# A change to a kernel

A Trainium2 kernel in Tile. Each change is traced through the code before it is run; then its result is given, and at the end why.

## The inputs

From the reference program:

~~~python
D_MODEL = 1024
BATCH = 1
SEQ = 1024
DEPTH = 1
CHUNK = 64
Q_BLOCK = 128
MAX_STREAM_OFFSET = 65536
LRU_WIDTH = D_MODEL
LRU_BLOCKS = 8
CONV_WIDTH = 4
LRU_C = 8.0
ATTN_HEADS = 8
ATTN_HEAD_DIM = D_MODEL // (2 * ATTN_HEADS)
ATTN_V_DIM = 2 * ATTN_HEAD_DIM
ATTN_QK_WIDTH = ATTN_HEADS * 2 * ATTN_HEAD_DIM
ATTN_WIDTH = ATTN_HEADS * ATTN_V_DIM
ROPE_THETA = 500000.0
ROT_DIMS = ATTN_HEAD_DIM // 4
MEM_TOKENS = 256
MEM_HEADS = 4
MEM_HEAD_DIM = 128
MEM_WIDTH = MEM_HEADS * MEM_HEAD_DIM
N_GROUPS = 4
EXPERTS_PER_GROUP = 8
N_EXPERTS = N_GROUPS * EXPERTS_PER_GROUP
TOP_K = 2
EXPERT_FF = 512
EXPERT_BLOCK = 128
IN_WIDTHS = (LRU_WIDTH, LRU_WIDTH, ATTN_QK_WIDTH, ATTN_QK_WIDTH, ATTN_WIDTH, D_MODEL, D_MODEL)
EPS = 1e-6
NEG_INF = -1e30
kernel_name = "hybrid_rglru_diffattn_hiermoe_block"
~~~

## The kernel

This version passes the check below. Parts that the changes do not touch are left out, as marked.

~~~python
import math
from contextlib import ExitStack
import numpy as np
import concourse.bass as bass
import concourse.tile as tile
from concourse import mybir
from concourse._compat import with_exitstack
from concourse.masks import make_identity
F32 = mybir.dt.float32
F32R = mybir.dt.float32r
BF = mybir.dt.bfloat16
I32 = mybir.dt.int32
AF = mybir.ActivationFunctionType
OP = mybir.AluOpType
AX = mybir.AxisListType
PSUM = bass.MemoryType.PSUM
T = 1024
D = 1024
P = 128
NB = T // P
NH = 8
NE = 32
MT = 256
CAP = 96
EPS = 1e-6
NEG = -1e30
INV_FREQ = [math.exp(float(np.float32(-math.log(500000.0)) * np.float32(i) / np.float32(8))) for i in range(8)]
LAMBDA_INIT = 0.2
C_NMIX, C_NMEM = 0, 8
C_CW = 16
C_CB, C_BA, C_BX, C_LAM = 48, 56, 64, 72
C_QN, C_KN, C_SUB, C_CQ, C_CK, C_BR = 80, 81, 82, 83, 84, 85
NVEC = 86
R_GC, R_GS, R_L = 0, 64, 128
NROW = 384
class Weights:
    def __init__(self, nc, tc, pool, pieces):
        self.nc, self.tc, self.pool, self.pieces = nc, tc, pool, pieces
        self.raw, self.hl, self.h_ins, self.dma = {}, {}, [], []
        self.flying = 0
        self.loaded = self.split = self.used = 0
        self.load_ahead, self.split_ahead = 2, 2
        self.anchor, self.want, self.last, self.floor = None, False, None, None
    def after(self, ins, to, sync=False):
        self.tc.add_manual_dep(
            ins.ins, to.ins.name,
            mybir.DependencyInfo(mybir.DependencyClass.Sync if sync else mybir.DependencyClass.NoSync,
                                 mybir.DependencyReason.DATA),
            reason="bound the run-ahead of the weight stream")
    def load(self):
        while self.loaded < min(len(self.pieces), self.split + self.load_ahead):
            i = self.loaded
            t = self.pool.tile([P, 1024], F32, tag="s", name=f"wraw{i}")
# ... lines 54 to 71 left out
    def split_one(self):
        nc, i = self.nc, self.split
        if i >= self.loaded:
            self.load_ahead = max(self.load_ahead, 1)
            self.load()
        raw = self.raw.pop(i)
        h = self.pool.tile([P, 1024], F32R, tag="s", name=f"wh{i}")
        l = self.pool.tile([P, 1024], F32R, tag="s", name=f"wl{i}")
        ins = nc.scalar.activation(h, raw, AF.Copy)
        if self.anchor is not None:
            self.after(ins, self.anchor)
        self.h_ins.append(ins)
        nc.vector.tensor_sub(l, raw, h.bitcast(F32))
        self.hl[i] = (h, l)
        self.split += 1
        self.load()
    def prefetch(self, n):
        self.floor, self.load_ahead = self.last, n
        self.load()
    def seen(self, ins):
        self.last = ins
        if self.want:
            self.anchor, self.want = ins, False
    def tick(self, n=100):
        self.load()
        for _ in range(n):
            if self.split < min(len(self.pieces), self.used + self.split_ahead):
                self.split_one()
    def take(self, n=1):
        while self.split < self.used + n:
            self.split_one()
        r = [self.hl.pop(self.used + j) for j in range(n)]
        self.used += n
        self.want = True
        return r
@with_exitstack
def block_kernel(ctx, tc, a):
    nc = tc.nc
    NS = 51
    cp = ctx.enter_context(tc.tile_pool(name="cp", bufs=1))
    S = ctx.enter_context(tc.tile_pool(name="S", bufs=NS))
    sm = ctx.enter_context(tc.tile_pool(name="sm", bufs=4))
    GB = 0
    pb1 = ctx.enter_context(tc.tile_pool(name="pb1", bufs=4 - GB, space=PSUM))
    if GB:
        pbg = ctx.enter_context(tc.tile_pool(name="pbg", bufs=GB, space=PSUM))
    pb2 = ctx.enter_context(tc.tile_pool(name="pb2", bufs=2, space=PSUM))
    dp = ctx.enter_context(tc.tile_pool(name="dp", bufs=1, space=bass.MemoryType.DRAM))
    V, A, G, E = nc.vector, nc.scalar, nc.gpsimd, nc.tensor
    def slot(name, dt=F32, shape=(P, 1024)):
        return S.tile(list(shape), dt, tag="s", name=name)
    def bank(name, dt=F32, shape=(P, 512)):
        return pb1.tile(list(shape), dt, tag="b1", name=name)
    def bank2(name, dt=F32, shape=(P, 1024)):
        return pb2.tile(list(shape), dt, tag="b2", name=name)
    def f(x):
        return x.bitcast(F32)
    def mm3(out, lh, ll, rh, rl, start, stop):
        W.seen(E.matmul(out, lh, rh, start=start, stop=False))
        E.matmul(out, lh, rl, start=False, stop=False)
        E.matmul(out, ll, rh, start=False, stop=stop)
# ... lines 133 to 135 left out
    for kind, i in order:
        src = wqk if kind == "qk" else wv
# ... lines 138 to 141 left out
    EARLY = [1, 4]
    for c in EARLY:
        pieces += [wcm[c], wcm[8 + c]]
    LSEQ = ("I00 I01 I02 G00 X00 G01 I10 I11 X01 G10 X02 I20 X03 I12 G11 G20 X10 I21 I22 X11 X12 G21 "
            "X13 I30 X20 I31 I32 X21 G30 X22 G31 X23 I40 X30 I41 X31 I42 G40 X32 mr G41 X33 I50 X40 "
            "I51 X41 I52 G50 X42 G51 X43 I60 X50 I61 X51 I62 G60 X52 mk G61 X53 I70 X60 I71 X61 s2 "
            "I72 G70 X62 G71 mv o X70 X71 X63 X72 mt X73 ").split()
    for op in LSEQ:
        if op[0] == "I" and op[2] == "0" and int(op[1]) not in EARLY:
# ... lines 151 to 166 left out
    W = Weights(nc, tc, S, pieces)
    x_t = []
    for tb in range(NB):
# ... lines 170 to 173 left out
            W.load()
    vec = cp.tile([P, NVEC], F32, name="vec")
    nc.gpsimd.dma_start(vec, a["vec"])
    rowt = slot("row")
    row = rowt[:, 0:NROW]
    nc.gpsimd.dma_start(row, a["row"].to_broadcast([P, NROW]))
    posi = cp.tile([P, NB], I32, name="posi")
    nc.gpsimd.dma_start(posi, a["pos"])
    ident = cp.tile([P, P], F32, name="ident")
    make_identity(nc, ident)
    negh = cp.tile([P, 16], F32, name="negh")
    G.memset(negh, -0.5)
    ebase = cp.tile([P, 8], F32, name="ebase")
    G.memset(ebase, math.e)
    ones1 = cp.tile([P, 1], F32, name="ones1")
    G.memset(ones1, 1.0)
    def rstd_of(ss, n, cnt, name):
        t = sm.tile([P, 16], F32, tag="rs0", name=name + "m")
        r = sm.tile([P, 16], F32, tag="rs1", name=name + "r")
        G.tensor_scalar(t[:, :n], ss, 1.0 / cnt, EPS, op0=OP.mult, op1=OP.add)
        G.tensor_tensor(r[:, :n], t[:, :n], negh[:, :n], op=OP.pow)
        return r
    def sumsq(src, name, junk=None):
        junk = slot(name + "j", BF) if junk is None else junk
        ss = sm.tile([P, 16], F32, tag="ss", name=name + "s")
        A.activation(junk, src, AF.Square, accum_out=ss[:, 0:1])
        return ss
    def norm_rows(src, dst, name):
        ss = sumsq(src, name)
        r = rstd_of(ss[:, 0:1], 1, D, name)
        V.tensor_scalar(dst, src, r[:, 0:1], None, op0=OP.mult)
    def transposed(srcs, gain, dst_h, dst_l, name, nk=8):
        n = len(srcs) * P
        for k in range(nk):
            ps = bank(f"{name}p{k}")
            for j, s in enumerate(srcs):
                E.transpose(ps[:, j * P:(j + 1) * P], s[:, k * P:(k + 1) * P], ident)
            h, l = dst_h(k), dst_l(k)
            A.activation(h, ps[:, :n], AF.Copy, scale=gain[:, k:k + 1])
            V.scalar_tensor_tensor(l, ps[:, :n], gain[:, k:k + 1], f(h), op0=OP.mult, op1=OP.subtract)
    for tb in range(4):
        norm_rows(x_t[tb], x_t[tb], f"n1_{tb}")
# ... lines 216 to 220 left out
    for tb in range(4, 8):
        norm_rows(x_t[tb], x_t[tb], f"n1_{tb}")
    def second_half():
        transposed(x_t[4:8], gmix, lambda k: hH[k][:, 512:], lambda k: hL[k][:, 512:], "t1b")
# ... lines 225 to 227 left out
    for _ in range(5):
# ... lines 229 to 239 left out
    MAGIC = 12582912.0
    V.tensor_scalar(kk, ang, 1.0 / (2 * math.pi), MAGIC, op0=OP.mult, op1=OP.add)
    V.tensor_scalar(kk, kk, MAGIC, None, op0=OP.subtract)
# ... lines 243 to 250 left out
    V.tensor_tensor(ab, ab, ang, op=OP.max)
# ... lines 252 to 254 left out
    for src, dst, off in ((cs, ropeC, R_GC), (sn, ropeS, R_GS)):
# ... lines 256 to 266 left out
    neglam = cp.tile([P, 1], F32, name="neglam")
    V.tensor_sub(lam2[:, 4:5], lam2[:, 3:4], lam2[:, 2:3])
    V.tensor_scalar(neglam, lam2[:, 4:5], -LAMBDA_INIT, None, op0=OP.add)
    gq = cp.tile([P, 2], F32, name="gq")
# ... lines 271 to 274 left out
    gsub = cp.tile([P, 1], F32, name="gsub")
    V.tensor_scalar(gsub, vec[:, C_SUB:C_SUB + 1], 1.0 - LAMBDA_INIT, None, op0=OP.mult)
    qk_d = [dp.tile([2, P, T], F32, name=f"qk_d{h}") for h in range(NH)]
    v_d = [dp.tile([2, P, 2, 512], F32, name=f"v_d{i}") for i in range(NH // 2)]
    def split(src, h, l):
        A.activation(h, src, AF.Copy)
        V.tensor_tensor(l, src, f(h), op=OP.subtract)
    def tm_proj(w, qr, name):
        ps = bank2(name, F32, (P, 2, 512))
        for j in range(2):
            c = slice((2 * qr + j) * P, (2 * qr + j) * P + P)
            for k in range(8):
                wh, wl = (x[:, (k % 2) * 512:(k % 2) * 512 + 512] for x in w[k // 2])
                mm3(ps[:, j, :], hH[k][:, c], hL[k][:, c], wh, wl, k == 0, k == 7)
            W.tick(1)
        return ps
    def qk_steps(u):
        w = W.take(4)
        out = None
        for qr in range(4):
# ... lines 295 to 299 left out
            ss = sm.tile([P, 16], F32, tag="ss", name=f"ssq{u}_{qr}")
# ... lines 301 to 341 left out
    def run(gen):
        for _ in gen:
            pass
    W.split_ahead = 4
# ... lines 346 to 351 left out
    NL = 0
    for kind, i in order[1:len(order) - NL]:
        run(qk_steps(i) if kind == "qk" else v_steps(i))
    W.split_ahead = 2
    tg_d = dp.tile([16, P, T], F32, name="tg_d")
    def cm_unit(w, xh, xl, ps_halves):
        wh, wl = w
        for half in range(2):
            c = slice(half * 512, half * 512 + 512)
            for k in range(8):
                kc = slice(k * P, k * P + P)
                mm3(ps_halves[half], wh[:, kc], wl[:, kc], xh[k][:, c], xl[k][:, c], k == 0, k == 7)
    lin_d = dp.tile([2 * len(EARLY), P, T], F32, name="lin_d")
    FG = 4
    def proj_steps(j, fn, scale, dst):
        w = W.take(1)[0]
        t = slot(f"tg{j}")
        for half in range(2):
            ps = pbg.tile([P, 512], F32, tag="bg", name=f"pga{j}_{half}") if GB else bank(f"pga{j}_{half}")
# ... lines 371 to 381 left out
    oT_d = dp.tile([NH, P, T], F32, name="oT_d")
# ... lines 383 to 406 left out
    CUTS = {1: [256], 2: [256], 3: [384], 4: [512], 5: [512, 256], 6: [512, 256], 7: [512, 384], 8: [512, 512]}
    wtile, wT, po = {}, {}, {}
    st_p = {}
    def scores(h, qb):
        nk = qb + 1
        n = nk * P
        st = sm.tile([P, 6], F32, tag="st", name=f"st{h}_{qb}")
        mx, ls, rl = st[:, 0:2], st[:, 2:4], st[:, 4:6]
        pp, pss = [], []
        pt = slot(f"p{h}_{qb}", F32, (P, 2, 512)) if nk <= 4 else None
# ... lines 417 to 438 left out
    def combine(h, qb):
        pp, ls, rl = st_p.pop((h, qb))
        n = (qb + 1) * P
        V.reciprocal(rl, ls)
        V.tensor_scalar(rl[:, 1:2], rl[:, 1:2], neglam, None, op0=OP.mult)
        G.tensor_scalar(pp[1][:, :n], pp[1][:, :n], rl[:, 1:2], 0.0, op0=OP.mult, op1=OP.add)
        V.scalar_tensor_tensor(pp[0][:, :n], pp[0][:, :n], rl[:, 0:1], pp[1][:, :n], op0=OP.mult, op1=OP.add)
        wtile[h, qb] = pp[0]
# ... lines 447 to 469 left out
    def pv(h, g):
        if g % 2 == 0:
            po[h, g // 2] = bank(f"po{h}_{g // 2}")
        out = po[h, g // 2][:, (g % 2) * 256:(g % 2) * 256 + 256]
        vh, vl = v_hl[h]
        tiles = wT.pop((h, g))
        for kb in range(2 * g + 2):
            th, tl = tiles[kb // 2]
            mm3(out, vh[:, kb, :], vl[:, kb, :], th[:, kb % 2, :], tl[:, kb % 2, :], kb == 0, kb == 2 * g + 1)
    nrm = {}
    def norm1(h, half):
        ps = po.pop((h, half))
        t = slot(f"o{h}_{half}", F32, (P, 2, 512))
        o, sq = t[:, 0], t[:, 1]
        A.activation(o, ps, AF.Copy)
        A.activation(sq, ps, AF.Square)
        nrm[h, half] = (o, sq)
    def norm2(h, half):
        o, sq = nrm[h, half]
        pss = bank(f"pss{h}_{half}")
        for j in range(4):
            E.matmul(pss[:, j:j + 1], sq[:, j * P:(j + 1) * P], ones1, start=True, stop=True)
        ss = sm.tile([P, 16], F32, tag="ss", name=f"sso{h}_{half}")
        V.tensor_copy(ss[:, 0:4], pss[:, 0:4])
        r = rstd_of(ss[:, 0:4], 4, 128, f"ro{h}_{half}")
        nrm[h, half] = (o, r)
    def norm3(h, half):
        o, r = nrm.pop((h, half))
        pr = bank(f"pr{h}_{half}")
        for j in range(4):
            E.transpose(pr[:, j * P:(j + 1) * P], r[:, j:j + 1].to_broadcast([P, P]), ident)
        V.scalar_tensor_tensor(o, o, gsub, pr, op0=OP.mult, op1=OP.mult)
        nc.scalar.dma_start(oT_d[h][:, half * 512:half * 512 + 512], o)
    def filler():
        for kind, i in order[len(order) - NL:]:
            yield from qk_steps(i) if kind == "qk" else v_steps(i)
        for j in range(16):
            yield from proj_steps(j, AF.Tanh, 0.5, tg_d[j])
        for j in range(2 * len(EARLY)):
            yield from proj_steps(16 + j, AF.Copy, 1.0, lin_d[j])
# ... lines 510 to 512 left out
    def feed(us):
        quota[0] += us
        while quota[0] > 0 and alive[0]:
            try:
                quota[0] -= next(stream)
            except StopIteration:
                alive[0] = False
    later = []
    def after(n, fn, *args):
        later.append([n, fn, args])
    def advance():
        now = [x for x in later if x[0] <= 0]
        later[:] = [x for x in later if x[0] > 0]
        for x in later:
            x[0] -= 1
        for _, fn, args in now:
            fn(*args)
    def post_T(h, g):
        w_transpose(h, g)
        after(PL, post_pv, h, g)
    def post_pv(h, g):
        pv(h, g)
        if g == 3:
            v_hl.pop(h)
        if g % 2 == 1:
            norm1(h, g // 2)
            after(N2, norm2, h, g // 2)
            after(N2 + 1, norm3, h, g // 2)
    TL, PL, N2 = (0, 1, 1)
    FEEDS = [2.5] + [1.7] * 2 + [1.3] * 5
    FEEDS = FEEDS if isinstance(FEEDS, list) else [FEEDS] * 8
    FQ = [1.2, 1.0, 1.0, 1.0, 1.0, 1.0, 1.0, 1.0]
    FV = [3, 3, 2.5, 4.5, 0.5, 2.5, 2.5, 2.5, 1.3, 2.5, 2.5, 2.5, 3.7, 2.5, 2.5, 1.3,
# ... lines 546 to 552 left out
    HL = (1, 3, 5, 5, 6, 7)
# ... lines 554 to 573 left out
    lv = cp.tile([P, 5, 8], F32, name="lv")
# ... lines 575 to 578 left out
    V.tensor_tensor(t1, t0, lam, op=OP.min)
    V.tensor_scalar(t0, t0, 0.0, None, op0=OP.max)
    G.tensor_tensor(t2_, ebase[:, 0:8], t1, op=OP.pow)
    V.tensor_scalar(t3, t2_, 2.0, None, op0=OP.add)
    V.reciprocal(t3, t3)
    V.tensor_tensor(t3, t3, t2_, op=OP.mult)
    V.tensor_tensor(t4, t3, t3, op=OP.mult)
    V.memset(t5, 1.0 / 19.0)
    for n in range(17, 0, -2):
        V.tensor_tensor(t5, t5, t4, op=OP.mult)
        V.tensor_scalar(t5, t5, 1.0 / n, None, op0=OP.add)
    V.tensor_tensor(t5, t5, t3, op=OP.mult)
    V.scalar_tensor_tensor(t5, t5, 2.0, t0, op0=OP.mult, op1=OP.add)
# ... lines 592 to 596 left out
    def memory_rows():
        memT = [[slot(f"mT{i}{p}", F32R, (P, 4, MT)) for i in range(2)] for p in range(2)]
        mrow = []
        for i in range(2):
            t = slot(f"mem{i}")
            nc.sync.dma_start(t, a["mem"][i * P:(i + 1) * P, :])
            norm_rows(t, t, f"nm{i}")
            mrow.append(t)
        transposed(mrow, vec[:, C_NMEM:C_NMEM + 8], lambda k: memT[0][k // 4][:, k % 4, :],
                   lambda k: memT[1][k // 4][:, k % 4, :], "tm")
        return memT
    K1 = math.sqrt(2.0 / math.pi)
    zr, lru = [], {}
    def lru_proj(c, i, name):
        if c in EARLY:
            t = slot(name)
            nc.sync.dma_start(t, lin_d[2 * EARLY.index(c) + i])
            return t
        ps = bank2(name)
        cm_unit(W.take()[0], hH, hL, [ps[:, 0:512], ps[:, 512:]])
        return ps
    def lru_in(c):
        ps = lru_proj(c, 0, f"pin{c}")
        xc = slot(f"xc{c}")
        cw = lambda j: vec[:, C_CW + j * 8 + c:C_CW + j * 8 + c + 1]
        A.activation(xc, ps, AF.Identity, bias=vec[:, C_CB + c:C_CB + c + 1], scale=cw(3))
# ... lines 623 to 635 left out
    def lru_gate(c):
        ps = lru_proj(c, 1, f"pgt{c}")
        gl = slot(f"gl{c}")
        A.activation(gl, ps, AF.Square)
        G.tensor_scalar(gl, gl, 0.044715, 1.0, op0=OP.mult, op1=OP.add)
        zr.append(gl)
        W.tick()
        yield
        V.tensor_tensor(gl, gl, ps, op=OP.mult)
        A.activation(gl, gl, AF.Tanh, scale=K1)
        V.scalar_tensor_tensor(gl, gl, 1.0, ps, op0=OP.add, op1=OP.mult)
        yield
# ... lines 648 to 659 left out
        at, q = slot(f"a{c}"), slot(f"q{c}")
        A.activation(at, tr, AF.Exp, bias=lv[:, 0, c:c + 1], scale=lv[:, 0, c:c + 1])
        A.activation(tr, tr, AF.Tanh, bias=lv[:, 1, c:c + 1], scale=lv[:, 1, c:c + 1])
        A.activation(q, at, AF.Square)
        V.scalar_tensor_tensor(tr, q, 1.0, tr, op0=OP.add, op1=OP.mult)
        A.activation(tr, tr, AF.Sqrt, scale=0.25, bias=lv[:, 4, c:c + 1])
        V.scalar_tensor_tensor(ti, ti, 1.0, xc, op0=OP.add, op1=OP.mult)
        yield
        V.tensor_tensor(ti, ti, tr, op=OP.mult)
        V.tensor_tensor_scan(q, at, ti, 0.0, op0=OP.mult, op1=OP.add)
        yield
        V.scalar_tensor_tensor(zr[c], zr[c], 0.5, q, op0=OP.mult, op1=OP.mult)
        yield
    def memory_keys():
        w = W.take(4)
        ktm = slot("ktm", F32, (P, 2, 512))
        for i in range(2):
# ... lines 677 to 684 left out
            ss = sm.tile([P, 16], F32, tag="ss", name=f"ssm{i}")
# ... lines 686 to 717 left out
    OS = 2
# ... lines 719 to 735 left out
    W.split_ahead = 4
# ... lines 737 to 753 left out
    for j in range(8):
# ... lines 755 to 757 left out
        ps = bank2(f"pya{j}")
        cm_unit(w, oH, oL, [ps[:, 0:512], ps[:, 512:]])
        W.tick()
        V.scalar_tensor_tensor(t, t, 1.0, ps, op0=OP.add, op1=OP.mult)
        ma.append(t)
    del oH, oL
    zH, zL = [], []
    for c in range(8):
        zH.append(slot(f"zH{c}", F32R))
        zL.append(slot(f"zL{c}", F32R))
        split(zr[c], zH[c], zL[c])
    del zr
    mH, mL = [], []
    for j in range(8):
# ... lines 772 to 774 left out
        ps = bank2(f"pyr{j}")
        cm_unit(w, zH, zL, [ps[:, 0:512], ps[:, 512:]])
        V.scalar_tensor_tensor(tr, tr, 1.0, ps, op0=OP.add, op1=OP.mult)
        V.tensor_tensor(m, m, tr, op=OP.add)
        mH.append(slot(f"mH{j}", F32R))
        mL.append(slot(f"mL{j}", F32R))
        A.activation(mH[j], m, AF.Copy, scale=0.5)
        V.scalar_tensor_tensor(mL[j], m, 0.5, f(mH[j]), op0=OP.mult, op1=OP.subtract)
        W.tick()
        ma[j] = None
    del zH, zL, m
    HN = 2
    h3_d = dp.tile([T, D], F32, name="h3_d")
    gffn, gncx = slot("gffn"), slot("gncx")
    nc.sync.dma_start(gncx, a["ncx"].to_broadcast([P, D]))
    nc.sync.dma_start(gffn, a["nffn"].to_broadcast([P, D]))
    gcq = cp.tile([P, 1], F32, name="gcq")
    V.tensor_scalar(gcq, vec[:, C_CQ:C_CQ + 1], 128.0 ** -0.5, None, op0=OP.mult)
    wr = slot("wr", F32, (P, 8, 36))
    wrs = slot("wrs", F32R, (P, 8, 72))
    nc.sync.dma_start(wr, a["w_r"])
    A.activation(wrs[:, :, 0:36], wr, AF.Copy)
    V.tensor_tensor(wrs[:, :, 36:72], wr, f(wrs[:, :, 0:36]), op=OP.subtract)
    def row_norm(src, gain, name):
        t = slot(f"t{name}")
        ss = sumsq(src, name, t)
        r = rstd_of(ss[:, 0:1], 1, D, name)
        V.scalar_tensor_tensor(t, src, r[:, 0:1], gain, op0=OP.mult, op1=OP.mult)
        return t
    def pair_T(src, kp, name):
        ps = bank(name, F32, (P, 2, 256))
        for kk_ in range(2):
            k = 2 * kp + kk_
            for j in range(2):
                E.transpose(ps[:, kk_, j * P:(j + 1) * P], src[j][:, k * P:(k + 1) * P], ident)
        t = slot(name + "s", F32R, (P, 2, 2, 256))
        split(ps, t[:, 0], t[:, 1])
        return t
    hc, cq, cqT, cqr, pe_, om, h3 = {}, {}, {}, {}, {}, {}, {}
    def st_A(g):
        xn = [row_norm(x1[tb], gncx, f"n2_{tb}") for tb in (2 * g, 2 * g + 1)]
        hc[g] = [pair_T(xn, kp, f"phc{g}_{kp}") for kp in range(4)]
    def st_P(tb):
        ps = bank(f"pcq{tb}")
        c = slice((tb % 2) * P, (tb % 2) * P + P)
        for k in range(8):
# ... lines 821 to 824 left out
        qt = slot(f"cq{tb}", F32, (P, 2, 512))
        A.activation(qt[:, 0], ps, AF.Copy)
        A.activation(qt[:, 1], ps, AF.Square)
        ss = sm.tile([P, 16], F32, tag="ss", name=f"ssc{tb}")
        V.tensor_reduce(ss[:, 0:4], qt[:, 1].rearrange("p (h d) -> p h d", h=4), axis=AX.X, op=OP.add)
        cqr[tb] = rstd_of(ss[:, 0:4], 4, 128, f"rc{tb}")
        cq[tb] = qt
        if tb % 2 == 1:
            del hc[tb // 2]
    def st_T(tb):
        qt = cq.pop(tb)
        pt = bank(f"pcqT{tb}")
        for hh in range(4):
            E.transpose(pt[:, hh * P:(hh + 1) * P], qt[:, 0, hh * P:(hh + 1) * P], ident)
        qT = slot(f"cqT{tb}", F32R, (P, 2, 512))
        A.activation(qT[:, 0], pt, AF.Copy, scale=gcq)
        V.scalar_tensor_tensor(qT[:, 1], pt, gcq, f(qT[:, 0]), op0=OP.mult, op1=OP.subtract)
        cqT[tb] = qT
    def st_S(tb):
# ... lines 844 to 848 left out
        mx = sm.tile([P, 8], F32, tag="mmx", name=f"mmx{tb}")
        V.tensor_reduce(mx[:, 0:4], pS, axis=AX.X, op=OP.max, negate=True)
        V.tensor_tensor(mx[:, 4:8], mx[:, 0:4], r[:, 0:4], op=OP.mult)
        ls = sm.tile([P, 8], F32, tag="mls", name=f"mls{tb}")
# ... lines 853 to 860 left out
    def st_O(g, heads):
        for hh in heads:
            ps = bank(f"ppT{g}_{hh}", F32, (P, 2, 256))
            for kb in range(2):
                for j in range(2):
                    E.transpose(ps[:, kb, j * P:(j + 1) * P], pe_[2 * g + j][:, hh, kb * P:(kb + 1) * P], ident)
            t = slot(f"pT{g}_{hh}", F32R, (P, 2, 2, 256))
            split(ps, t[:, 0], t[:, 1])
            pmT[g, hh] = t
        pe_done[g] = pe_done.get(g, 0) + len(heads)
        if pe_done[g] == 4:
            del pe_[2 * g], pe_[2 * g + 1]
    def st_M(g, hp):
        ps = bank(f"pmo{g}_{hp}", F32, (P, 2, 256))
        for i in range(2):
            hh = 2 * hp + i
            t = pmT.pop((g, hh))
            vc = slice(hh * P, hh * P + P)
            for kb in range(2):
                mm3(ps[:, i, :], mvH[:, kb, vc], mvL[:, kb, vc], t[:, 0, kb, :], t[:, 1, kb, :], kb == 0, kb == 1)
        t = slot(f"om{g}_{hp}", F32R, (P, 2, 2, 256))
        split(ps, t[:, 0], t[:, 1])
        om.setdefault(g, {})[hp] = t
    def st_C(tb):
        if tb >= NB - HN:
            ps = [bank(f"pco{tb}_{hf}") for hf in range(2)]
        else:
            both = bank2(f"pco{tb}")
# ... lines 889 to 893 left out
                t = om[tb // 2][hh // 2]
                mm3(ps[hf], t[:, 0, hh % 2, c], t[:, 1, hh % 2, c], wco[hh][0][:, oc], wco[hh][1][:, oc],
                    hh == 0, hh == 3)
        W.tick()
        return ps if tb >= NB - HN else [both]
    def st_N(tb, ps):
        x, t = x1[tb], slot(f"n3_{tb}")
        ss = sm.tile([P, 16], F32, tag="ss", name=f"n3_{tb}s")
        n = len(ps)
        parts = [slice(i * D // n, (i + 1) * D // n) for i in range(n)]
        for i, c in enumerate(parts):
            V.tensor_tensor(x[:, c], x[:, c], ps[i], op=OP.add)
            A.activation(t[:, c], x[:, c], AF.Square, accum_out=ss[:, i:i + 1])
        nc.scalar.dma_start(a["out"][tb * P:(tb + 1) * P, :], x)
        if n == 2:
            m, r = (sm.tile([P, 16], F32, tag=f"rs{i}", name=f"n3_{tb}r{i}") for i in range(2))
            G.tensor_scalar(ss[:, 0:1], ss[:, 0:1], 1.0, D * EPS, op0=OP.mult, op1=OP.add)
            G.tensor_scalar(m[:, 0:1], ss[:, 1:2], ss[:, 0:1], 1.0 / D, op0=OP.add, op1=OP.mult)
            G.tensor_tensor(r[:, 0:1], m[:, 0:1], negh[:, 0:1], op=OP.pow)
        else:
            r = rstd_of(ss[:, 0:1], 1, D, f"n3_{tb}")
        for c in parts:
            V.scalar_tensor_tensor(t[:, c], x[:, c], r[:, 0:1], gffn[:, c], op0=OP.mult, op1=OP.mult)
        h3[tb] = t
        nc.scalar.dma_start(h3_d[tb * P:(tb + 1) * P, :], t)
        x1[tb] = None
    h3T, lgT = {}, {}
    def st_R(tb):
        src = h3.pop(tb)
        c = slice((tb % 2) * P, (tb % 2) * P + P)
        for kq in range(2):
            ps = bank(f"ph3T{tb}_{kq}", F32, (P, 4, P))
            for kk_ in range(4):
                k = 4 * kq + kk_
                E.transpose(ps[:, kk_, :], src[:, k * P:(k + 1) * P], ident)
            if tb % 2 == 0:
                h3T[tb // 2, kq] = [slot(f"h3T{tb}_{kq}_{i}", F32R, (P, 4, 256)) for i in range(2)]
            t = h3T[tb // 2, kq]
            split(ps, t[0][:, :, c], t[1][:, :, c])
    def st_L(g):
        pl = bank(f"plog{g}", F32, (P, 256))[0:72]
        for k in range(8):
            t = h3T[g, k // 4]
            for i in range(2):
                W.last = E.matmul(pl, wrs[:, k, :], t[i][:, k % 4, :], start=k + i == 0, stop=k + i == 8)
            if k % 4 == 3:
                del h3T[g, k // 4]
        lgT[g] = slot(f"lgT{g}", F32, (P, 256))[0:72]
        A.activation(lgT[g], pl, AF.Identity, bias=vec[0:72, C_BR:C_BR + 1])
    def st_l(g):
        src = lgT.pop(g)
        pt = bank(f"plgT{g}", F32, (P, 2, 36))
        for j in range(2):
            W.last = E.matmul(pt[:, j, :], src[:, j * P:(j + 1) * P], id2, start=True, stop=True)
        V.tensor_copy(lg[:, 2 * g:2 * g + 2, :], pt)
    rpool = {}
    def rt(name, *shape, dt=F32):
        n = math.prod(shape)
        if dt not in rpool or rpool[dt][1] + n > 1024:
            rpool[dt] = [slot(name, dt), 0]
        t, o = rpool[dt]
        rpool[dt][1] = o + n
        v = t[:, o:o + n]
        if len(shape) > 1:
            names = "abcd"[:len(shape)]
            v = v.rearrange(f"p ({' '.join(names)}) -> p {' '.join(names)}", **dict(zip(names, shape)))
        return v
    im99 = rt("im99", 8)
    G.iota(im99, pattern=[[1, 8]], base=-99, channel_multiplier=0, allow_small_or_imprecise_dtypes=True)
    slots = rt("slots", CAP)
    G.iota(slots, pattern=[[1, CAP]], base=0, channel_multiplier=0, allow_small_or_imprecise_dtypes=True)
    dcode = rt("dcode", 2, NB)
    G.iota(dcode, pattern=[[0, 2], [P, NB]], base=-2 * T, channel_multiplier=1, allow_small_or_imprecise_dtypes=True)
    jp = slot("jp")[:, 0:P]
    G.iota(jp, pattern=[[1, 128]], base=0, channel_multiplier=-1, allow_small_or_imprecise_dtypes=True)
    tri = cp.tile([P, 128], BF, name="tri")
    V.tensor_scalar(tri, jp, 0.0, None, op0=OP.is_gt)
    del jp
    onesb = cp.tile([P, 128], BF, name="onesb")
    V.memset(onesb, 1.0)
    ohf = rt("ohf", 2, NB, 32)
    mb = cp.tile([P, NB, 32], BF, name="mb")
    lgf = rt("lg", NB * 36)
    lg = lgf.rearrange("p (a b) -> p a b", a=NB)
    rk, ew, ewl = rt("rk", 2, NB), rt("ew", 2, NB), rt("ewl", 2, NB)
    ewh = sm.tile([P, 2, NB], F32R, name="ewh", bufs=1)
    id2 = rt("id2", 36)[0:72]
    V.tensor_tensor(id2, ident[0:72, 0:36], ident[0:72, 36:72], op=OP.add)
    coded = []
    def st_route(b0, n2):
        bs = slice(b0, b0 + n2)
        tmp = slot(f"route{b0}")
        off = [0]
        def tt(*shape):
            n = math.prod(shape)
            v = tmp[:, off[0]:off[0] + n]
            off[0] += n
            names = "abcd"[:len(shape)]
            return v.rearrange(f"p ({' '.join(names)}) -> p {' '.join(names)}", **dict(zip(names, shape)))
        def b3(ap, n):
            return ap[:, :, None].to_broadcast([P, n2, n])
        def first_hot(v, mxv, n):
            e, mn = tt(n2, n), tt(n2)
            iv = im99[:, None, 0:n].to_broadcast([P, n2, n])
            V.tensor_tensor(e, v, b3(mxv, n), op=OP.is_equal)
            V.tensor_tensor(e, e, iv, op=OP.mult)
            V.tensor_reduce(mn, e, axis=AX.X, op=OP.min)
            V.tensor_tensor(e, iv, b3(mn, n), op=OP.is_equal)
            return e
        gm, gd, sg, gval = tt(n2), tt(n2, 4), tt(n2), tt(n2)
        gl_ = lg[:, bs, 0:4]
        V.tensor_reduce(gm, gl_, axis=AX.X, op=OP.max)
        V.tensor_tensor(gd, gl_, b3(gm, 4), op=OP.subtract)
        A.activation(gd, gd, AF.Exp)
        ohg = first_hot(gl_, gm, 4)
        sel, el = tt(n2, 4, 8), tt(n2, 8)
        V.tensor_tensor(sel, lg[:, bs, 4:36].rearrange("p t (g e) -> p t g e", g=4),
                        ohg[:, :, :, None].to_broadcast([P, n2, 4, 8]), op=OP.mult)
        V.tensor_reduce(el, sel.rearrange("p t g e -> p t e g"), axis=AX.X, op=OP.add)
        m1, m2, dn = tt(n2), tt(n2), tt(n2)
        V.tensor_reduce(m1, el, axis=AX.X, op=OP.max)
        oh1 = first_hot(el, m1, 8)
        V.scalar_tensor_tensor(el, oh1, NEG, el, op0=OP.mult, op1=OP.add)
        V.tensor_reduce(m2, el, axis=AX.X, op=OP.max)
        oh2 = first_hot(el, m2, 8)
        for k, o in enumerate((oh1, oh2)):
            V.tensor_tensor(ohf[:, k, bs].rearrange("p t (g e) -> p t g e", g=4),
                            ohg[:, :, :, None].to_broadcast([P, n2, 4, 8]),
                            o[:, :, None, :].to_broadcast([P, n2, 4, 8]), op=OP.mult)
        V.tensor_tensor(mb[:, bs], ohf[:, 0, bs], ohf[:, 1, bs], op=OP.add)
        yield
        prk = bank(f"prk{b0}", F32, (P, n2, 32))
        for t in range(b0):
            E.matmul(prk, onesb, mb[:, t:t + 1, :].to_broadcast([P, n2, 32]), start=t == 0, stop=False)
        E.matmul(prk, tri, mb[:, bs], start=b0 == 0, stop=False)
        for t in range(n2 - 1):
            E.matmul(prk[:, t + 1:, :], onesb, mb[:, b0 + t:b0 + t + 1, :].to_broadcast([P, n2 - 1 - t, 32]),
                     start=False, stop=t == n2 - 2)
        V.tensor_reduce(sg, gd, axis=AX.X, op=OP.add)
        V.reciprocal(gval, sg)
        V.tensor_tensor(m2, m2, m1, op=OP.subtract)
        A.activation(m2, m2, AF.Exp)
        V.tensor_scalar(dn, m2, 1.0, None, op0=OP.add)
        V.reciprocal(dn, dn)
        V.tensor_tensor(ew[:, 0, bs], dn, gval, op=OP.mult)
        V.tensor_tensor(ew[:, 1, bs], ew[:, 0, bs], m2, op=OP.mult)
        V.tensor_copy(ewh[:, :, bs], ew[:, :, bs])
        V.tensor_tensor(ewl[:, :, bs], ew[:, :, bs], f(ewh[:, :, bs]), op=OP.subtract)
        va = rt(f"vals{b0}", 2, n2, 3, 32, dt=F32R)
        oh = rt(f"ohs{b0}", 2, n2, CAP, dt=F32R)
        def value(i, c):
            V.tensor_tensor(va[:, :, :, i, :], ohf[:, :, bs], c[:, :, bs, None].to_broadcast([P, 2, n2, 32]),
                            op=OP.mult)
        value(0, dcode)
        rtmp = tt(2, n2, 32)
        for k in range(2):
            V.tensor_tensor(rtmp[:, k], ohf[:, k, bs], prk, op=OP.mult)
        V.tensor_reduce(rk[:, :, bs], rtmp, axis=AX.X, op=OP.add)
        for k in range(2):
            V.tensor_tensor(oh[:, k], slots[:, None, :].to_broadcast([P, n2, CAP]),
                            rk[:, k, bs, None].to_broadcast([P, n2, CAP]), op=OP.is_equal)
        value(1, f(ewh))
        value(2, ewl)
        coded.append([(oh[:, k, t, :], va[:, k, t]) for k in range(2) for t in range(n2)])
        yield
    AS = [3,7]
    x1 = []
    for tb in range(NB):
        t = slot(f"x1_{tb}")
        nc.sync.dma_start(t, a["x"][tb * P:(tb + 1) * P, :])
        x1.append(t)
    for hf in range(2):
        w = W.take(4)
        for tb in range(NB):
            ps = bank(f"pwo{hf}_{tb}")
            c = slice(tb * P, tb * P + P)
            for k in range(8):
                kc = slice((k % 2) * 512, (k % 2) * 512 + 512)
                mm3(ps, mH[k][:, c], mL[k][:, c], w[k // 2][0][:, kc], w[k // 2][1][:, kc], k == 0, k == 7)
            oc = slice(hf * 512, hf * 512 + 512)
            V.tensor_tensor(x1[tb][:, oc], x1[tb][:, oc], ps, op=OP.add)
            W.tick()
            if hf == 1 and tb in AS:
                st_A(AS.index(tb))
    del mH, mL, w
    wcq, wco = W.take(4), None
    NG_ = NB // 2
    PF = 12,20,28,36,41
    SEQ = ("P0 T0 P1 T1 S0 S1 P2 P3 O00 O01 O02 T2 O03 T3 M00 M01 C0 A2 S2 S3 N0 C1 N1 P4 O10 O11 P5 "
           "O12 O13 T5 M10 M11 T4 A3 S5 R0 C2 R1 L0 S4 l0 r0 C3 N2 N3 P6 O20 O21 P7 T6 O22 O23 M21 f0 "
           "f1 T7 S6 M20 q0 R2 S7 R3 O30 L1 C4 O32 N4 l1 r1 R4 O33 O31 C5 N5 f2 M31 M30 f3 C6 N6 R5 "
           "L2 C7 N7 R6 f4 l2 R7 q1 L3 l3 r2 q2 ")
    done = set()
    routes = [st_route(0, 2), st_route(2, 2), st_route(4, 4)]
    pco = {}
    for op in SEQ.split():
        kind, n = op[0], int(op[1])
        if kind == "P":
            st_P(n)
            if n == NB - 1:
                wcq = None
        elif kind == "T":
            st_T(n)
        elif kind == "S":
            st_S(n)
        elif kind == "A":
            st_A(n)
        elif kind == "O":
            st_O(n, (int(op[2]),))
        elif kind == "M":
            st_M(n, int(op[2]))
        elif kind == "C":
            if wco is None:
                wco = W.take(4)
                W.split_ahead = 0
            pco[n] = st_C(n)
            if n % 2 == 1 and n - 1 in done or n % 2 == 0 and n + 1 in done:
                del om[n // 2]
            done.add(n)
        elif kind == "N":
            st_N(n, pco.pop(n))
        elif kind == "R":
            st_R(n)
        elif kind == "L":
            st_L(n)
        elif kind == "l":
            st_l(n)
        elif kind == "w":
            for _ in range(n):
                W.split_one()
        elif kind == "f":
            W.prefetch(PF[n])
        else:
            last = W.last
            next(routes[n])
    del wco, gffn, gncx, mkH, mkL, mvH, mvL, om, pco
    def b3(ap, n):
        return ap[:, :, None].to_broadcast([P, NB, n])
    pTi, pTw = bank("pTi", F32, (P, 32))[0:CAP], bank("pTw", F32, (P, 2, 32))[0:CAP]
    todo = [(x, w) for g in coded[:-1] for w in (0, 1) for x in g] + [(x, w) for w in (0, 1) for x in coded[-1]]
    for n, ((o, v), w) in enumerate(todo):
        W.last = E.matmul(pTw if w else pTi, o, v[:, 1:3, :] if w else v[:, 0, :], start=n in (0, len(coded[0])),
                          stop=n in (len(todo) - 1, len(todo) - 1 - len(coded[-1])))
        if n == 0:
            W.after(W.last, last)
    del coded
    def table(code, parts, w_, ix):
        V.tensor_scalar(ix, code, 2.0 * T, None, op0=OP.add)
        V.tensor_copy(w_, parts[:, 0])
        V.tensor_tensor(w_, w_, parts[:, 1], op=OP.add)
    wts = cp.tile([P, 32], F32, name="wts")[0:CAP]
    idx = cp.tile([P, 32], I32, name="idx")[0:CAP]
    table(pTi, pTw, wts, idx)
    xe = slot("xe")[0:CAP]
    G.memset(xe, 0.0)
    def gather(xe, tok):
        G.indirect_dma_start(out=xe, out_offset=None, in_=h3_d[:, :],
                             in_offset=bass.IndirectOffsetOnAxis(ap=tok, axis=0),
                             bounds_check=T - 1, oob_is_err=False)
    def ex_prep(n, xe):
        xh, xl = slot(f"xeh{n}", F32R, (P, 8, P))[:, :, 0:CAP], slot(f"xel{n}", F32R, (P, 8, P))[:, :, 0:CAP]
        for hf in range(2):
            ps = bank(f"pxe{n}_{hf}", F32, (P, 4, P))[:, :, 0:CAP]
            for k in range(4):
                kk_ = hf * 4 + k
                W.after(E.transpose(ps[:, k, :], xe[:, kk_ * P:(kk_ + 1) * P], ident[0:CAP, 0:CAP]), W.last)
            with tc.high_priority(offset=300):
                split(ps, xh[:, hf * 4:hf * 4 + 4, :], xl[:, hf * 4:hf * 4 + 4, :])
        return xh, xl
    def ex_gu(n, x, take, mid):
        pgu = bank2(f"pgu{n}")[0:CAP]
        for k in range(8):
            wh, wl = take()
# ... lines 1167 to 1169 left out
            mid(k)
        th = slot(f"th{n}", F32, (P, 512))[0:CAP]
        with tc.high_priority(offset=300):
            A.activation(th, pgu[:, 0:512], AF.Silu)
            V.tensor_tensor(th, th, pgu[:, 512:], op=OP.mult)
        return th
    def ex_at(n, th):
        pa = bank(f"pa{n}", F32, (P, 4, P))[:, :, 0:CAP]
        for k in range(4):
            E.transpose(pa[:, k, :], th[:, k * P:(k + 1) * P], ident[0:CAP, 0:CAP])
        ah = slot(f"ah{n}", F32R, (P, 2, 4, P))[:, :, :, 0:CAP]
        with tc.high_priority(offset=300):
            split(pa, ah[:, 0], ah[:, 1])
        return ah
    def ex_down(n, ah, take, wcol, dest, mid=lambda k: None):
        py = [bank(f"py{n}_{hf}")[0:CAP] for hf in range(2)]
# ... lines 1186 to 1195 left out
        G.indirect_dma_start(out=a["out"][:, :], out_offset=bass.IndirectOffsetOnAxis(ap=dest, axis=0),
                             in_=y, in_offset=None, bounds_check=T - 1, oob_is_err=False, compute_op=OP.add)
    def take_static():
        r = W.take()[0]
        W.tick()
        return r
    W.flying = 4
    W.split_ahead, W.load_ahead = 3,37
    gather(xe, idx[:, 0:1])
    nblk, xend, xst, one32 = (lgf[:, i * 32:(i + 1) * 32] for i in range(4))
    nmi = cp.tile([P, 1], I32, name="nmi")
# ... lines 1207 to 1212 left out
        V.tensor_scalar(nblk, pcn, float(CAP), None, op0=OP.is_gt)
# ... lines 1214 to 1216 left out
        V.tensor_tensor_scan(xend, one32, nblk, 0.0, op0=OP.mult, op1=OP.add)
        V.tensor_tensor(xst, xend, nblk, op=OP.subtract)
        V.tensor_copy(nmi, xend[:, 31:32])
    for _ in range(4):
# ... lines 1221 to 1224 left out
    LK = 2
    def last_at(k):
        if k == LK:
            ahs.append(ex_at(str(NE - 1), ths.pop(0)))
    for e in range(NE + 1):
        def mid(k):
            if k == 2 and e > 0:
                ahs.append(ex_at(str(e - 1), ths.pop(0)))
            if k == 4 and e + 1 < NE:
                xs_.append(ex_prep(str(e + 1), xe))
                if e + 2 < NE:
                    gather(xe, idx[:, e + 2:e + 3])
# ... lines 1237 to 1246 left out
    ebi = cp.tile([P, 1], I32, name="ebi")
    V.memset(bno, 0.0)
    n_more = nc.values_load(nmi[0:1, 0:1], min_val=0, max_val=2 * T // CAP)
    with tc.For_i(0, n_more, 1):
        ohe, tmp = rt("ohe", 32), rt("otmp", 32)
        V.tensor_scalar(tmp, xst, bno, None, op0=OP.is_le)
        V.scalar_tensor_tensor(ohe, xend, bno, tmp, op0=OP.is_gt, op1=OP.mult)
        V.tensor_tensor(tmp, ohe, xst, op=OP.mult)
# ... lines 1255 to 1260 left out
        V.tensor_scalar(bno, bno, 1.0, None, op0=OP.add)
# ... lines 1262 to 1264 left out
        V.tensor_reduce(mt, pr_, axis=AX.X, op=OP.add)
# ... lines 1266 to 1272 left out
        pt = bank("pTabx", F32, (P, 4))[0:CAP]
# ... lines 1274 to 1279 left out
        idxx = cp.tile([P, 1], I32, name="idxx")[0:CAP]
# ... lines 1281 to 1286 left out
        def take_dyn():
            nm, k = srcs.pop(0)
            raw, h, l = ring[len(srcs) % 3]
            nc.sync.dma_start(raw, a[nm][bass.ds(er, 1), k * P:(k + 1) * P, :].rearrange("o p d -> (o p) d"))
            split(raw, h, l)
            return h, l
        th = ex_gu("x", ex_prep("x", xe), take_dyn, lambda k: None)
        ex_down("x", ex_at("x", th), take_dyn, wx, idxx)
def _layout(i):
# ... lines 1296 to 1298 left out
    def cm(m):
        n = m.shape[1] // 128
        return np.ascontiguousarray(m.reshape(8, 128, n, 128).transpose(2, 1, 0, 3)).reshape(n, 128, 1024)
    def tm(m, c):
        kk, n, r = m.shape[0] // 128, m.shape[1] // c, 1024 // c
        x = m.reshape(kk // r, r, 128, n, c).transpose(3, 0, 2, 1, 4)
        return np.ascontiguousarray(x).reshape(n, kk // r, 128, 1024)
    def col(v):
        return v.reshape(-1, 128).T
    lru_in, gate, q, k, v, g_lru, g_attn = np.split(w, 7, axis=1)
    qk = np.stack([q.reshape(1024, 8, 128), k.reshape(1024, 8, 128)], axis=2).reshape(1024, 2048)
    vec = np.concatenate([
        col(g["norm_mix"][0]), col(g["norm_mem"][0]), col(g["conv_w"][0].reshape(-1)),
        col(g["conv_b"][0]), col(g["lru_ba"][0]), col(g["lru_bx"][0]), col(g["lru_lambda"][0]),
        np.tile(g["q_norm"][0], 2)[:, None], np.tile(g["k_norm"][0], 2)[:, None],
# ... lines 1314 to 1331 left out
def kernel(**inputs):
# ... lines 1333 to 1336 left out
    for name, v in _layout(inputs).items():
        arrays[f"in_{name}"] = v
        aps[name] = nc.dram_tensor(f"in_{name}", v.shape, mybir.dt.from_np(v.dtype), kind="ExternalInput").ap()
    aps["out"] = nc.dram_tensor("out", (T, D), F32, kind="ExternalOutput").ap()
# ... lines 1341 to 1345 left out
~~~

## The check

Each version is built for the chip and then run in the instruction-level simulator with its race detector on. The run must end, and the outputs must be finite and agree with the reference within bounds. A version can fail by a data race, a semaphore race, a deadlock, NaN or inf, wrong values, a read of memory that it has not written, or a refusal by the build. The simulator fills memory that was never written with NaN and refuses most reads of bytes that still belong to an earlier tile. Tile gives a tile its slot at its first write; tiles of one tag take their slots in the order in which the code first writes them, while other ready work may be reordered; a deadlock over slots is found when the kernel is built.

## Change 1, to the kernel above

~~~diff
--- before.py
+++ after.py
@@ -177,6 +177,9 @@
     rowt = slot("row")
     row = rowt[:, 0:NROW]
     nc.gpsimd.dma_start(row, a["row"].to_broadcast([P, NROW]))
+    gcol = cp.tile([P, 8], F32, name="gcol")
+    with nc.allow_non_contiguous_dma(reason="1024 gains, one per channel"):
+        nc.gpsimd.dma_start(gcol, a["nffn"].rearrange("o (k p) -> p (o k)", p=P))
     posi = cp.tile([P, NB], I32, name="posi")
     nc.gpsimd.dma_start(posi, a["pos"])
     ident = cp.tile([P, P], F32, name="ident")
@@ -793,6 +796,7 @@
     wr = slot("wr", F32, (P, 8, 36))
     wrs = slot("wrs", F32R, (P, 8, 72))
     nc.sync.dma_start(wr, a["w_r"])
+    V.tensor_tensor(wr, wr, gcol[:, :, None].to_broadcast([P, 8, 36]), op=OP.mult)
     A.activation(wrs[:, :, 0:36], wr, AF.Copy)
     V.tensor_tensor(wrs[:, :, 36:72], wr, f(wrs[:, :, 0:36]), op=OP.subtract)
     def row_norm(src, gain, name):
@@ -897,55 +901,58 @@
         W.tick()
         return ps if tb >= NB - HN else [both]
     def st_N(tb, ps):
-        x, t = x1[tb], slot(f"n3_{tb}")
+        x = x1[tb]
         ss = sm.tile([P, 16], F32, tag="ss", name=f"n3_{tb}s")
         n = len(ps)
         parts = [slice(i * D // n, (i + 1) * D // n) for i in range(n)]
         for i, c in enumerate(parts):
             V.tensor_tensor(x[:, c], x[:, c], ps[i], op=OP.add)
-            A.activation(t[:, c], x[:, c], AF.Square, accum_out=ss[:, i:i + 1])
+            A.activation(ps[i], x[:, c], AF.Square, accum_out=ss[:, i:i + 1])
         nc.scalar.dma_start(a["out"][tb * P:(tb + 1) * P, :], x)
         if n == 2:
-            m, r = (sm.tile([P, 16], F32, tag=f"rs{i}", name=f"n3_{tb}r{i}") for i in range(2))
+            m = sm.tile([P, 16], F32, tag="rs0", name=f"n3_{tb}r0")
             G.tensor_scalar(ss[:, 0:1], ss[:, 0:1], 1.0, D * EPS, op0=OP.mult, op1=OP.add)
             G.tensor_scalar(m[:, 0:1], ss[:, 1:2], ss[:, 0:1], 1.0 / D, op0=OP.add, op1=OP.mult)
-            G.tensor_tensor(r[:, 0:1], m[:, 0:1], negh[:, 0:1], op=OP.pow)
+            G.tensor_tensor(r3[:, tb:tb + 1], m[:, 0:1], negh[:, 0:1], op=OP.pow)
         else:
-            r = rstd_of(ss[:, 0:1], 1, D, f"n3_{tb}")
-        for c in parts:
-            V.scalar_tensor_tensor(t[:, c], x[:, c], r[:, 0:1], gffn[:, c], op0=OP.mult, op1=OP.mult)
-        h3[tb] = t
+            m = sm.tile([P, 16], F32, tag="rs0", name=f"n3_{tb}r0")
+            G.tensor_scalar(m[:, 0:1], ss[:, 0:1], 1.0 / D, EPS, op0=OP.mult, op1=OP.add)
+            G.tensor_tensor(r3[:, tb:tb + 1], m[:, 0:1], negh[:, 0:1], op=OP.pow)
+    uses = [0] * NB
+    def used(tb):
+        uses[tb] += 1
+        if uses[tb] == 2:
+            x1[tb] = None
+    def st_H(tb):
+        t = slot(f"n3_{tb}")
+        V.scalar_tensor_tensor(t, x1[tb], r3[:, tb:tb + 1], gffn, op0=OP.mult, op1=OP.mult)
         nc.scalar.dma_start(h3_d[tb * P:(tb + 1) * P, :], t)
-        x1[tb] = None
-    h3T, lgT = {}, {}
+        used(tb)
+    xT = {}
     def st_R(tb):
-        src = h3.pop(tb)
-        c = slice((tb % 2) * P, (tb % 2) * P + P)
         for kq in range(2):
-            ps = bank(f"ph3T{tb}_{kq}", F32, (P, 4, P))
+            ps = bank(f"pxT{tb}_{kq}", F32, (P, 4, P))
             for kk_ in range(4):
                 k = 4 * kq + kk_
-                E.transpose(ps[:, kk_, :], src[:, k * P:(k + 1) * P], ident)
-            if tb % 2 == 0:
-                h3T[tb // 2, kq] = [slot(f"h3T{tb}_{kq}_{i}", F32R, (P, 4, 256)) for i in range(2)]
-            t = h3T[tb // 2, kq]
-            split(ps, t[0][:, :, c], t[1][:, :, c])
-    def st_L(g):
-        pl = bank(f"plog{g}", F32, (P, 256))[0:72]
+                E.transpose(ps[:, kk_, :], x1[tb][:, k * P:(k + 1) * P], ident)
+            t = xT[tb, kq] = slot(f"xT{tb}_{kq}", F32R, (P, 2, 4, P))
+            split(ps, t[:, 0], t[:, 1])
+        used(tb)
+    def st_L(tb):
+        pl = bank(f"plog{tb}", F32, (P, P))[0:72]
         for k in range(8):
-            t = h3T[g, k // 4]
+            t = xT[tb, k // 4]
             for i in range(2):
-                W.last = E.matmul(pl, wrs[:, k, :], t[i][:, k % 4, :], start=k + i == 0, stop=k + i == 8)
+                W.last = E.matmul(pl, wrs[:, k, :], t[:, i, k % 4, :], start=k + i == 0, stop=k + i == 8)
             if k % 4 == 3:
-                del h3T[g, k // 4]
-        lgT[g] = slot(f"lgT{g}", F32, (P, 256))[0:72]
-        A.activation(lgT[g], pl, AF.Identity, bias=vec[0:72, C_BR:C_BR + 1])
-    def st_l(g):
-        src = lgT.pop(g)
-        pt = bank(f"plgT{g}", F32, (P, 2, 36))
-        for j in range(2):
-            W.last = E.matmul(pt[:, j, :], src[:, j * P:(j + 1) * P], id2, start=True, stop=True)
-        V.tensor_copy(lg[:, 2 * g:2 * g + 2, :], pt)
+                del xT[tb, k // 4]
+        lgT[tb] = slot(f"lgT{tb}", F32, (P, P))[0:72]
+        A.activation(lgT[tb], pl, AF.Copy)
+    lgT = {}
+    def st_l(tb):
+        pt = bank(f"plgT{tb}", F32, (P, 36))
+        W.last = E.matmul(pt, lgT.pop(tb), id2, start=True, stop=True)
+        V.scalar_tensor_tensor(lg[:, tb, :], pt, r3[:, tb:tb + 1], brow, op0=OP.mult, op1=OP.add)
     rpool = {}
     def rt(name, *shape, dt=F32):
         n = math.prod(shape)
@@ -973,7 +980,11 @@
     V.memset(onesb, 1.0)
     ohf = rt("ohf", 2, NB, 32)
     mb = cp.tile([P, NB, 32], BF, name="mb")
-    lgf = rt("lg", NB * 36)
+    lgf, brow, r3 = rt("lg", NB * 36), rt("brow", 36), rt("r3", NB)
+    pbr = bank("pbr")
+    E.transpose(pbr[:, 0:P], vec[:, C_BR:C_BR + 1].to_broadcast([P, P]), ident)
+    V.tensor_copy(brow, pbr[:, 0:36])
+    del pbr
     lg = lgf.rearrange("p (a b) -> p a b", a=NB)
     rk, ew, ewl = rt("rk", 2, NB), rt("ew", 2, NB), rt("ewl", 2, NB)
     ewh = sm.tile([P, 2, NB], F32R, name="ewh", bufs=1)
@@ -1029,16 +1040,6 @@
         for t in range(n2 - 1):
             E.matmul(prk[:, t + 1:, :], onesb, mb[:, b0 + t:b0 + t + 1, :].to_broadcast([P, n2 - 1 - t, 32]),
                      start=False, stop=t == n2 - 2)
-        V.tensor_reduce(sg, gd, axis=AX.X, op=OP.add)
-        V.reciprocal(gval, sg)
-        V.tensor_tensor(m2, m2, m1, op=OP.subtract)
-        A.activation(m2, m2, AF.Exp)
-        V.tensor_scalar(dn, m2, 1.0, None, op0=OP.add)
-        V.reciprocal(dn, dn)
-        V.tensor_tensor(ew[:, 0, bs], dn, gval, op=OP.mult)
-        V.tensor_tensor(ew[:, 1, bs], ew[:, 0, bs], m2, op=OP.mult)
-        V.tensor_copy(ewh[:, :, bs], ew[:, :, bs])
-        V.tensor_tensor(ewl[:, :, bs], ew[:, :, bs], f(ewh[:, :, bs]), op=OP.subtract)
         va = rt(f"vals{b0}", 2, n2, 3, 32, dt=F32R)
         oh = rt(f"ohs{b0}", 2, n2, CAP, dt=F32R)
         def value(i, c):
@@ -1052,6 +1053,16 @@
         for k in range(2):
             V.tensor_tensor(oh[:, k], slots[:, None, :].to_broadcast([P, n2, CAP]),
                             rk[:, k, bs, None].to_broadcast([P, n2, CAP]), op=OP.is_equal)
+        V.tensor_reduce(sg, gd, axis=AX.X, op=OP.add)
+        V.reciprocal(gval, sg)
+        V.tensor_tensor(m2, m2, m1, op=OP.subtract)
+        A.activation(m2, m2, AF.Exp)
+        V.tensor_scalar(dn, m2, 1.0, None, op0=OP.add)
+        V.reciprocal(dn, dn)
+        V.tensor_tensor(ew[:, 0, bs], dn, gval, op=OP.mult)
+        V.tensor_tensor(ew[:, 1, bs], ew[:, 0, bs], m2, op=OP.mult)
+        V.tensor_copy(ewh[:, :, bs], ew[:, :, bs])
+        V.tensor_tensor(ewl[:, :, bs], ew[:, :, bs], f(ewh[:, :, bs]), op=OP.subtract)
         value(1, f(ewh))
         value(2, ewl)
         coded.append([(oh[:, k, t, :], va[:, k, t]) for k in range(2) for t in range(n2)])
@@ -1078,11 +1089,19 @@
     del mH, mL, w
     wcq, wco = W.take(4), None
     NG_ = NB // 2
-    PF = 12,20,28,36,41
-    SEQ = ("P0 T0 P1 T1 S0 S1 P2 P3 O00 O01 O02 T2 O03 T3 M00 M01 C0 A2 S2 S3 N0 C1 N1 P4 O10 O11 P5 "
-           "O12 O13 T5 M10 M11 T4 A3 S5 R0 C2 R1 L0 S4 l0 r0 C3 N2 N3 P6 O20 O21 P7 T6 O22 O23 M21 f0 "
-           "f1 T7 S6 M20 q0 R2 S7 R3 O30 L1 C4 O32 N4 l1 r1 R4 O33 O31 C5 N5 f2 M31 M30 f3 C6 N6 R5 "
-           "L2 C7 N7 R6 f4 l2 R7 q1 L3 l3 r2 q2 ")
+    idx = cp.tile([P, 32], I32, name="idx")[0:CAP]
+    V.memset(idx[:, 0:1], 2 * T)
+    nil = slot("nil", F32, (P, NVEC))[0:CAP]
+    G.memset(nil, 0.0)
+    G.indirect_dma_start(out=nil, out_offset=None, in_=a["vec"][:, :],
+                         in_offset=bass.IndirectOffsetOnAxis(ap=idx[:, 0:1], axis=0), bounds_check=P - 1,
+                         oob_is_err=False)
+    del nil
+    PF = 12,20,28,33,41
+    SEQ = ("P0 T0 P1 T1 S0 S1 P2 P3 O00 O01 O02 T2 O03 T3 M00 M01 C0 A2 S2 S3 N0 C1 H0 N1 P4 O10 O11 P5 H1 "
+           "O12 O13 T5 M10 M11 T4 A3 S5 R0 C2 R1 L0 S4 L1 l0 l1 r0 C3 N2 N3 H2 P6 O20 H3 O21 P7 T6 O22 O23 M21 f0 "
+           "f1 T7 S6 M20 q0 R2 S7 R3 O30 L2 C4 L3 O32 N4 l2 l3 r1 R4 O33 O31 H4 C5 N5 f2 M31 M30 H5 f3 C6 L4 N6 R5 "
+           "L5 l4 R6 C7 N7 l5 q1 L6 R7 l6 L7 l7 r2 f4 H6 H7 q2 ")
     done = set()
     routes = [st_route(0, 2), st_route(2, 2), st_route(4, 4)]
     pco = {}
@@ -1118,6 +1137,8 @@
             st_L(n)
         elif kind == "l":
             st_l(n)
+        elif kind == "H":
+            st_H(n)
         elif kind == "w":
             for _ in range(n):
                 W.split_one()
@@ -1138,12 +1159,12 @@
             W.after(W.last, last)
     del coded
     def table(code, parts, w_, ix):
-        V.tensor_scalar(ix, code, 2.0 * T, None, op0=OP.add)
+        ins = V.tensor_scalar(ix, code, 2.0 * T, None, op0=OP.add)
         V.tensor_copy(w_, parts[:, 0])
         V.tensor_tensor(w_, w_, parts[:, 1], op=OP.add)
+        return ins
     wts = cp.tile([P, 32], F32, name="wts")[0:CAP]
-    idx = cp.tile([P, 32], I32, name="idx")[0:CAP]
-    table(pTi, pTw, wts, idx)
+    W.anchor, W.want = table(pTi, pTw, wts, idx), False
     xe = slot("xe")[0:CAP]
     G.memset(xe, 0.0)
     def gather(xe, tok):
~~~

### Trace

**Step 1, the hunks in order.**
- `gcol` [P,8] in `cp`, filled by a strided gpsimd DMA from `a["nffn"]`.
- `wr` is multiplied by `gcol` before `wrs` is made.
- `st_N` drops its tag `s` tile, sends Square into `ps[i]`, and writes `r3[:, tb]`.
- `st_H` is new: slot `n3_{tb}`, the store to `h3_d`, and `used`.
- `st_R` transposes raw `x1[tb]` and takes two slots per tb.
- `st_L` and `st_l` go per tb, with banks `plog`, `plgT` and slot `lgT`.
- `rt` gains `brow` (36) and `r3` (8). Bank `pbr` is new.
- The weight arithmetic in `st_route` moves later.
- `idx` moves up with a memset, and a dummy gather goes into `nil`.
- `PF[3]` goes from 36 to 33, and `SEQ` is new.
- `table` returns an instruction that becomes `W.anchor`.

**Step 2, gain folding.** `"o (k p) -> p (o k)"` gives `gcol[p,k] = nffn[k*128+p]`. `st_R` puts channel `k*128+p` on partition p for k. The broadcast over 36 columns multiplies the matching row of `wr`. `st_l` then computes `pt * r3 + brow`, so the row factor and bias come last. The algebra agrees.

**Step 3, bias row.** The transpose of `vec[:, C_BR]` broadcast to [P,P] puts all 128 values in every row. `brow` keeps 36. The old form added rows 0..71 and summed both halves through `id2`. The contents of rows 36..71 come from `_layout`, whose line is left out. All of `vec` is written by its DMA.

**Step 4, operands.** The Square writes fp32 into PSUM, which ScalarE may do according to the Trainium skill's PSUM page. It follows the V add that reads the same `ps[i]`, and the tile tracking orders the two. The GpSimd operands `m`, `ss`, `r3` and `negh` are all SBUF. In `st_L` the start is at k=0,i=0 and the stop only at k=7,i=1, so each group in `plog` is well formed.

**Step 5, definitions before reads.** N0 precedes H0 and R0; N4 precedes R4 and H4; N7 precedes R7 and H7. `l0 l1` come before `r0`, `l2 l3` before `r1`, and `l4`..`l7` before `r2`. Each tb has one R and one H, so `x1[tb]` becomes None only after its second use. H6 and H7 precede the gathers from `h3_d`. In the route, `ew`, `ewh` and `ewl` are still made before `value(1)` and `value(2)`.

**Step 6, dummy gather.** `idx[:,0:1]` is 2048 on 96 partitions. Bound 127 with `oob_is_err=False` skips every row. `nil` was zeroed and nobody reads it. The later table overwrites `idx`. This place closes.

**Step 7, does the small-tile pool still fit one slot?** im99 8, slots 96 (104), dcode 16 (120), ohf 512 (632), lg 288 (920), brow 36 (956), r3 8 (964), rk 16 (980), ew 16 (996), ewl 16 (1012). Then `id2` asks for 36, and 1012+36 = 1048 meets `rpool[dt][1] + n > 1024`. A second F32 slot opens. Before the change the sum with id2 was 1004, so one slot sufficed. The second slot stays live through the last `l`, and beyond it, since `ohe` and `otmp` are taken from it.

**Step 8, slots of tag `s` at f3.** `NS = 51`. The printed sequence is `M31 M30 H5 f3 C6 L4 N6 R5 L5 l4 R6 C7`. `prefetch(33)` loads to split+33. `W.split_ahead = 0` was set after `wco` was taken, so split equals used and 33 raw tiles stay unread until the experts.

Other tiles whose last access lies after f3:
- F32 pool slots: 2
- F32R pool slot from q0 (384+384 = 768), read by the table matmuls: 1
- `wrs`: 1
- `gffn`, for H6 and H7: 1
- `wco`, 4 pieces of h and l, for C6 and C7: 8
- `om[3]`, two tiles: 2
- `x1` 5, 6, 7: 3
- `xT[4,0]`, `xT[4,1]`: 2
- route tmp of `r1`, read in `q1`: 1

The sum is 21, and 21+33 = 54. More than 51 is no deadlock by itself if earlier work can free slots without a new one.

**Step 9, what can drain?** The 33 raws are first written before any later tile of the tag. The L4 matmuls read `xT[4]` and need only bank `plog4`, which frees 2. The R5 transposes read `x1_5` and need banks `pxT5_0` and `pxT5_1`, which frees 1; H5 is already past. C6 and N6 need no slot now, and return their two banks. That leaves 18, and 18+33 = 51: the raws all fit and nothing is free.

The next tile of the tag is `lgT4`, written by `A.activation(lgT[tb], pl, AF.Copy)`. It would be tile 52.

**Step 10, can anything else release one?** `wco` and `om[3]` end at C7. With `tb >= NB - HN` (7 ≥ 6), C7 uses `bank`, tag `b1`, 4 buffers. First writes in `b1` go in order: `plog4`, `pxT5_0`, `pxT5_1`, `plog5`, `plgT4`, `pxT6_0`, `pxT6_1`, then `pco7_0`. `plog4` is held until `lgT4` is written. The two `pxT5` banks are held until `split(ps, t[:, 0], t[:, 1])` writes `xT[5]`, which queues behind `lgT4`. `plog5` cannot be first written because its matmul reads `xT[5]`. So `pco7` cannot start, although one bank is free.

`x1_6` and `x1_7` need R and H, whose slots or banks come later. `gffn` needs H7. The route tmp needs `q1`, whose `prk` bank is later still. The raws need the experts. A cycle results.

**Step 11, the same place before the change.** At the old f3 there were 22 others with 36 raws. R5 wrote its splits into already allocated `h3T[2]` tiles, so L2 could drain 4 slots and `h3[5]` 1. Its `plog2` held a single bank and N6's add released `pco6`, so C7 could run and free 10. That escape is gone: L4, R5 and L5 stand before C7, and each needs a new slot.

**Step 12, f4 and the tail.** At the new f4: two F32 pool slots, two F32R, `gffn`, `x1` 6 and 7, and one tmp make 8, plus 41 is 49. H6 and H7 can proceed there, and q2's two slots fit after them. f4 is not the tight point.

**Step 13, weighing.** Values and definition orders close on the printed lines, apart from the unseen layout of the bias rows. The finding is the slot cycle at `lgT4` after f3, exact to one slot and tipped by `id2` spilling into a second pool slot. It does not depend on timing and would be found when the build assigns slots. The doubt is that the count leaves no margin and part of `load` is left out. The forecast is a deadlock over tag `s`.

Verdict before the run: it deadlocks (chance of passing: 35 in 100).

### Result

The version deadlocked.

~~~text
DeadlockException: Deadlock detected!
Tile lgT4_11019 (needed by I-11020, InstActivation from kernel.py::950) is waiting for a slot of tag 's' of pool 'S' (bufs=51); all of that tag's slots are held by gffn_8938, id2_8965, im99_8950, om3_0_10960, om3_1_10944, route2_10824, vals0_10657, wh92_9587, wh93_9593, wh94_9854, wh95_9860, wl92_9588, wl93_9594, wl94_9855, wl95_9861, wraw100_10574, wraw101_10576, wraw102_10578, wraw103_10580, wraw104_10582, wraw105_10584, wraw106_10586, wraw107_10588, wraw108_10590, wraw109_10592, wraw110_10594, wraw111_10596, wraw112_10598, wraw113_10600, wraw114_10602, wraw115_10604, wraw116_10915, wraw117_ [cut]
If the tiles on a line above must be live at the same time, raise bufs= for their tag or give some of them another tag.
  line 1362, in kernel: with tile.TileContext(nc, schedule_with_timeline_sim=True) as tc:
~~~

## Why change 1 failed

Another version passed the same check. Against the failing version:

~~~diff
--- before.py
+++ after.py
@@ -1097,11 +1097,11 @@
                          in_offset=bass.IndirectOffsetOnAxis(ap=idx[:, 0:1], axis=0), bounds_check=P - 1,
                          oob_is_err=False)
     del nil
-    PF = 12,20,28,33,41
+    PF = 12,20,28,36,41
     SEQ = ("P0 T0 P1 T1 S0 S1 P2 P3 O00 O01 O02 T2 O03 T3 M00 M01 C0 A2 S2 S3 N0 C1 H0 N1 P4 O10 O11 P5 H1 "
            "O12 O13 T5 M10 M11 T4 A3 S5 R0 C2 R1 L0 S4 L1 l0 l1 r0 C3 N2 N3 H2 P6 O20 H3 O21 P7 T6 O22 O23 M21 f0 "
-           "f1 T7 S6 M20 q0 R2 S7 R3 O30 L2 C4 L3 O32 N4 l2 l3 r1 R4 O33 O31 H4 C5 N5 f2 M31 M30 H5 f3 C6 L4 N6 R5 "
-           "L5 l4 R6 C7 N7 l5 q1 L6 R7 l6 L7 l7 r2 f4 H6 H7 q2 ")
+           "f1 T7 S6 M20 q0 R2 S7 R3 O30 L2 C4 L3 O32 N4 l2 l3 r1 R4 O33 O31 H4 C5 N5 f2 L4 M31 M30 R5 H5 f3 C6 N6 "
+           "L5 l4 R6 C7 l5 H6 N7 q1 L6 R7 l6 L7 H7 l7 r2 f4 q2 ")
     done = set()
     routes = [st_route(0, 2), st_route(2, 2), st_route(4, 4)]
     pco = {}
~~~

The build stops on slots of tag `s` (`bufs=51`). The message names the waiting tile; the rule behind it is in the check's description: tiles of one tag are first written in code order.

`f3` calls `W.prefetch(PF[3])`, which puts 33 unread raws ahead of every later tile. After L4's and R5's reads of `xT[4]` and `x1_5` drain, 18 others stay: im99, id2, vals0, gffn, `wrs`, eight `wco` tiles, two om3, route2, `x1_6`, `x1_7`. 18 + 33 = 51. The message prints fifteen of these; its cut tail likely holds the other three, `wrs`, `x1_6` and `x1_7`.

`lgT4` must come next. The ten tiles of `wco` and `om[3]` go only after C7. C7's banks in `b1` (4) follow `plog4`, `pxT5_0`, `pxT5_1`, `plog5`. The first three wait for `lgT4` or `xT[5]`, and `plog5` cannot start without `xT[5]`.

The repair's `"f2 L4 M31 M30 R5 H5 f3"` writes `lgT4` and `xT[5]` before the raws that `f3` adds. Afterwards only `plog5`, `pxT6_0` and `pxT6_1` stall. `plgT4` drains without a slot, so one bank remains for `pco7_0` and then, likely, `pco7_1` once N7's add and Square are done with the first. C7 finishes and frees ten slots. This cures the cycle, even though `PF` rises from 33 to 36.

On a chip. The build stops while the instructions are being ordered, so no program exists and nothing reaches a chip.

The trace in hindsight. The forecast was right. Steps 8 to 10 decided it: the 21 tiles, less `xT[4]` and `x1_5`, give 18, and 18 + 33 = 51 fits the message, as does the named tile `lgT4`.

Step 13 is false in "exact to one slot and tipped by `id2`". Without the second pool slot the total is 50, so `lgT4` fits as the 51st. The first tile of `xT[5]` then needs one more, while `lgT4` is held until `plgT4`, whose bank follows `plog5`, which reads `xT[5]`. Two free slots were needed, not one (not run).

The result agrees with step 9's "The 33 raws", which rested on the partly left-out `load`, though the message is cut before its last raw. Step 3's bias layout is borne out by the repair, which keeps the `brow` lines and passed.

To carry over. When a reordered sequence puts a large prefetch before a stage that frees many slots of the same tag, list every tile first written between them and the PSUM banks those tiles hold; the freeing stage must be reachable with the slots that the prefetch leaves free or that drain before it.
